# A change to a kernel

A Trainium2 kernel in raw Bass. Each change is traced through the code before it is run; then its result is given, and at the end why.

## The inputs

From the reference program:

~~~python
D_MODEL = 1024
BATCH = 1
SEQ = 256
DEPTH = 2
DEC_BATCH = 8
DEC_SEQ = 1
PAST_LEN = 256
PAGE_SIZE = 128
F32 = jnp.float32
EPS = 1e-6
POOL_WIDTH = D_MODEL // 4
POOL_GROUPS = 4
POOL_GROUP_WIDTH = POOL_WIDTH // POOL_GROUPS
POOL_WINDOWS = (2, 4, 8, 16)
POOL_PREV = max(POOL_WINDOWS) - 1
DIFF_HEADS = 4
DIFF_HEAD_DIM = D_MODEL // 16
DIFF_V_DIM = 2 * DIFF_HEAD_DIM
QK_WIDTH = DIFF_HEADS * 2 * DIFF_HEAD_DIM
ATTN_WIDTH = DIFF_HEADS * DIFF_V_DIM
Q_BLOCK = 128
SSM_WIDTH = D_MODEL // 4
SSM_GROUP_CH = 16
SSM_GROUPS = SSM_WIDTH // SSM_GROUP_CH
SSM_STATE = 64
DT_MIN = 0.001
DT_MAX = 0.1
IN_WIDTH = POOL_WIDTH + 2 * QK_WIDTH + ATTN_WIDTH + SSM_WIDTH
MIX_WIDTH = POOL_WIDTH + ATTN_WIDTH + SSM_WIDTH
NUM_BUCKETS = 32
MAX_EXACT = NUM_BUCKETS // 2
MAX_DISTANCE = 128
N_EXPERTS = 64
TOP_K = 8
N_EXPERT_GROUPS = 8
TOPK_GROUPS = 4
D_EXPERT = D_MODEL // 4
D_SHARED = D_EXPERT
ROUTED_SCALE = 2.5
kernel_name = 'hybrid_pool_diffattn_s5_moe_step'
~~~

The reference program's inputs, by name, type and shape:

~~~text
x_prompt: float32 [1, 256, 1024]
x_sample: float32 [8, 1, 1024]
cache_k: float32 [21, 2, 128, 4, 128]
cache_v: float32 [21, 2, 128, 4, 128]
state_pool: float32 [8, 2, 15, 256]
state_ssm_re: float32 [8, 2, 16, 64]
state_ssm_im: float32 [8, 2, 16, 64]
page_table: int32 [8, 2]
c_prompt: float32 [1, 1024]
c_sample: float32 [8, 1024]
rel_bias: float32 [32, 4]
w_ada: float32 [2, 1024, 6144]
b_ada: float32 [2, 6144]
norm1_g: float32 [2, 1024]
norm2_g: float32 [2, 1024]
final_g: float32 [1024]
w_in: float32 [2, 1024, 2048]
w_out: float32 [2, 1024, 1024]
pool_w: float32 [2, 4, 64, 64]
pool_scale: float32 [2, 256]
lam_q1: float32 [2, 64]
lam_k1: float32 [2, 64]
lam_q2: float32 [2, 64]
lam_k2: float32 [2, 64]
subln_g: float32 [2, 128]
ssm_a_re: float32 [2, 16, 64]
ssm_a_im: float32 [2, 16, 64]
ssm_log_dt: float32 [2, 16]
ssm_b_re: float32 [2, 16, 64, 16]
ssm_b_im: float32 [2, 16, 64, 16]
ssm_c_re: float32 [2, 16, 16, 64]
ssm_c_im: float32 [2, 16, 16, 64]
ssm_d: float32 [2, 256]
glu_w: float32 [2, 256, 256]
glu_b: float32 [2, 256]
router_w: float32 [2, 1024, 64]
router_bias: float32 [2, 64]
exp_w_gate: float32 [2, 64, 1024, 256]
exp_w_up: float32 [2, 64, 1024, 256]
exp_w_down: float32 [2, 64, 256, 1024]
shared_w_gate: float32 [2, 1024, 256]
shared_w_up: float32 [2, 1024, 256]
shared_w_down: float32 [2, 256, 1024]
~~~

## The kernel

This version passes the check below. Parts that the changes do not touch are left out, as marked.

~~~python
import math
import numpy as np
import concourse.bass as bass
from concourse import mybir
F32 = mybir.dt.float32
I32 = mybir.dt.int32
U32 = mybir.dt.uint32
ACT = mybir.ActivationFunctionType
ALU = mybir.AluOpType
AX = mybir.AxisListType
P = 128
D = 1024
KD = D // P
DEPTH = 2
NP_ = 256
NS = 8
T = NP_ + NS
NC = 1 + NS
EPS = 1e-6
POOL_W, HEADS, HD, VD = 256, 4, 64, 128
WINDOWS = (2, 4, 8, 16)
PREV = 15
IN_W = 2048
C_POOL, C_Q, C_K, C_V, C_U = 0, 2, 6, 10, 14
PROJ = IN_W // P
ORDER = [C_U, C_U + 1, *range(C_U)]
SG, SN, SCH = 16, 64, 16
SC = SG * SN // P
PAST, PAGE = 256, 128
PAGES = PAST // PAGE
ROWS = NS * HEADS * 2
NE, TOPK, NG, TOPG = 64, 8, 8, 4
PG = NE // NG
assert TOPK == 8 and PG == 8
SCALE_R = 2.5
SEG = 2048
ADA_SEGS, IN_SEGS, OUT_SEGS = 6 * D // 256, IN_W // 256, D // 256
WIDE_ADA, WIDE_IN = ADA_SEGS // 2, IN_SEGS // 2
ADA_FIRST = 4
ADA_IN = {ADA_FIRST: 5, ADA_FIRST + 1: 8, ADA_FIRST + 2: 11}
ADA_ATTN = ADA_FIRST + len(ADA_IN)
ADA_RING = ADA_ATTN + 1
ADA_LOAD = {ADA_FIRST: 1, ADA_FIRST + 1: 2, ADA_FIRST + 2: 3, ADA_FIRST + 3: 4}
WIDE_OUT = WIDE_IN + WIDE_ADA - ADA_RING
WIDE_SHARED = WIDE_OUT + 1
WIDE_FILLS = WIDE_SHARED + 1
NARROW_OUT = 2 * (ADA_RING - ADA_FIRST)
NARROW_SHARED = NARROW_OUT + OUT_SEGS - 1
NARROW_FILLS = NARROW_SHARED + 1
assert WIDE_FILLS % 2 == 0 and NARROW_FILLS % 2 == 0
B = 64
SPARE = T * TOPK // (B + 1)
BLOCKS = NE + SPARE
assert NE // 2 == SPARE == 32
SPARE_AT = [(9 * s + 2) % SPARE for s in range(SPARE)]
# ... lines 56 to 67 stand in the diff
SPARE_STEPS = [n for n in range(NSTEP) if STEPS[n] >= NE]
MAIN_DOWN = [[n for n in range(r, NSTEP, NDOWN) if STEPS[n] < NE] for r in range(NDOWN)]
TOP = 16384
PAD = 4096
assert BLOCKS * B < TOP and T * TOPK < PAD
NEG = -1e30
ROUND = 12582912.0
TWO_PI_A = 6.28125
TWO_PI_B = 2 * math.pi - 6.28125
R_BADA, R_N1, R_N2, R_PS, R_SD, R_GB, R_SUB, R_AR, R_AI = 0, 48, 56, 64, 66, 68, 70, 71, 79
R_ALL = R_AI + SC
BUCKET_COLS = NP_ + P + 1
K_ID = 0
K_INV = K_ID + P
K_T = K_INV + 2 * NP_
K_HALF = K_T + NP_
K_LOW = K_HALF + 2
K_CMB = K_LOW + NG * NG
K_M0 = K_CMB + NS * HEADS
K_M1 = K_M0 + 1
K_AB = K_M1 + 1
K_BKT = K_AB + NS
K_LAM = K_BKT + PAST + 1
K_ONE = K_LAM + 2 * DEPTH
K_BEFORE = K_ONE + P
K_FIRST = K_BEFORE + P
K_SPARE = K_FIRST + NE
K_DST = K_SPARE + NE
K_Y = K_DST + 3 * TOPK
K_SUM = K_Y + 1
K_END = K_SUM + 32
def shape_constants():
    c = np.zeros((P, K_END), np.float32)
    c[:, K_ID:K_ID + P] = np.eye(P)
    t = np.arange(NP_)
    for half in range(4):
        rows = slice(64 * (half % 2), 64 * (half % 2) + 64)
        cols = slice(K_INV + NP_ * (half // 2), K_INV + NP_ * (half // 2) + NP_)
        c[rows, cols] = 1.0 / np.minimum(WINDOWS[half], t + 1)
    c[:, K_T:K_T + NP_] = t
    for h in range(2):
        c[64 * h:64 * h + 64, K_HALF + h] = 1.0
    low = np.arange(NG)[None, :] < np.arange(NG)[:, None]
    c[:, K_LOW:K_LOW + NG * NG] = low.reshape(-1)
    row = np.arange(ROWS)
    c[row, K_CMB + row // 2] = 1.0
# ... lines 114 to 137 left out
    def __init__(self, sem, per_layer, first=0):
        self.sem, self.per_layer, self.first = sem, per_layer, first
    def by(self, layer, k):
        return layer * self.per_layer + self.first + k
# ... lines 142 to 145 left out
        self.eng, self.sem, self.made = eng, sem, 0
# ... lines 147 to 154 left out
def program(nc, a, out):
# ... lines 156 to 163 left out
    def placed(name, of, first, shape, dt):
        return nc.alloc_sbuf_tensor_at(name, shape, dt, offset=places[of] + 4 * first)
    def sem(name):
        return keep(nc.semaphore(name))
    def sig(name, per_layer):
        return Signal(sem(name), per_layer)
    cst = sb("cst", [P, K_END])
    xT = sb("xT", [P, KD, T])
    hT = sb("hT", [P, KD, T])
    projT = sb("projT", [P, PROJ, T])
    mixT = sb("mixT", [P, KD, T])
    wide = sb("wide", [P, 2, 2, SEG])
    narrow = sb("narrow", [P, 2, SEG])
    vbuf = sb("vbuf", [P, 4, PAGES, 512])
    kbuf = sb("kbuf", [P, 2, PAGES, 512])
    sinT = sb("sinT", [P, SC, NP_])
    cosT = sb("cosT", [P, SC, NP_])
# ... lines 181 to 184 left out
    scratch = sb("scratch", [P, 4224])
# ... lines 186 to 188 left out
    h0T = sb("h0T", [P, 2, NS, SC])
    dtall = sb("dtall", [P, SG])
    bst = sb("bst", [P, 2, SC, SCH])
    crow = sb("crow", [P, 2, 2, SN])
    bpad = sb("bpad", [P, 2, SC, 2, SCH])
# ... lines 194 to 206 left out
    rowsS = sb("rowsS", [NS, 14 * P])
# ... lines 208 to 210 left out
    decS = sb("decS", [P, PAGES, ROWS])
    prodm = sb("prodm", [P, NS, HEADS, 2])
    qk = sb("qk", [P, NS, HEADS])
    aps = sb("aps", [ROWS, NS])
    wself = sb("wself", [NS, NS * HEADS])
    sm = sb("sm", [P, 64])
    sp_ = sb("sp_", [P, 24, SC])
    i0 = sb("i0", [P, 2, SC, NS])
    i0t = sb("i0t", [P, 2, SC, NS])
    stF = sb("stF", [P, 2, SC])
    stS = sb("stS", [P, 2, NS, SC])
    strow = sb("strow", [P, 2, P])
    rstd = sb("rstd", [P, T])
    scr = sb("scr", [P, 3, NE])
    g1 = sb("g1", [P, 3, NG])
    rank = sb("rank", [P, 3, NG])
    t8 = sb("t8", [P, 3, 8])
    gsum = sb("gsum", [P, 3])
    ps = keep(nc.psum_tensor("ps", [P, 8, 512], F32))
    skew = nc.dram_tensor("skew", (HEADS * P * BUCKET_COLS,), F32, kind="Internal").ap()
    hrows = nc.dram_tensor("hrows", (T, D), F32, kind="Internal").ap()
    yrows_k = nc.dram_tensor("yrows_k", (T * TOPK, D), F32, kind="Internal").ap()
    sgate = nc.dram_tensor("sgate", (NS, TOPK), F32, kind="Internal").ap()
    ident = cst[:, K_ID:K_ID + P]
    ones = cst[:, K_ONE:K_ONE + P]
    half = cst[:, K_HALF:K_HALF + 2]
    kspare = hT[:, :, :].rearrange("p k t -> p (k t)")[:, 0:2 * PAGES * 512].rearrange("p (j g n) -> p j g n", j=2, g=PAGES)
    kpages = [kbuf[:, 0], kbuf[:, 1], kspare[:, 0], kspare[:, 1]]
    vpages = [vbuf[:, 0], vbuf[:, 1], vbuf[:, 2], vbuf[:, 3], *kpages]
    xrows = projT[:, :, :].rearrange("p a b -> p (a b)")[:, 0:4 * D].rearrange("p (a b) -> p a b", a=4)
    skews = scratch[:, 0:HEADS * BUCKET_COLS].rearrange("p (h i) -> p h i", h=HEADS)
    modrow = scratch[:, 0:1024].rearrange("p (a b) -> p a b", a=2)
    modrow_late = placed("modrow_late", "cosT", 0, [P, 4, 512], F32)
    prod = scratch[:, 0:1024].rearrange("p (g n) -> p g n", g=PAGES)
    sbuf_s = scratch[:, 0:1024].rearrange("p (n m k) -> p n m k", n=2, m=2)
    sbuf_p = scratch[:, 1024:2048].rearrange("p (n m k) -> p n m k", n=2, m=2)
    sbuf_w = scratch[:, 2048:2560].rearrange("p (n k) -> p n k", n=2)
    sbuf_w0 = scratch[:, 2560:2816]
    sbuf_wT = scratch[:, 2816:3840].rearrange("p (n k q) -> p n k q", n=2, k=2)
    vflat = vbuf[:, :, :, :].rearrange("p a g n -> p (a g n)")
    ang = vflat[:, 0:4 * 512].rearrange("p (a j t) -> p a j t", a=4, j=2)
    osq = vflat[:, 0:HEADS * T].rearrange("p (h t) -> p h t", h=HEADS)
    od = vflat[:, 2 * HEADS * T:2 * HEADS * T + 512]
    oroot = vflat[:, HEADS * T:HEADS * T + T]
    rot = scratch[:, 0:3072].rearrange("p (a j t) -> p a j t", a=6, j=2)
    hs = scratch[:, 3072:3072 + 4 * T].rearrange("p (r j t) -> p r j t", r=2, j=2)
# ... lines 257 to 264 stand in the diff
    relbs = placed("relbs", "mixT", HEADS * P, [32, NS, HEADS, 2], F32)
    relbw = mixT[0:32, :, :].rearrange("p a b -> p (a b)")[:, 0:HEADS * P].rearrange("p (h q) -> p h q", h=HEADS)
    span = 2 * (PREV + NP_)
    ue, win_a, win_b = (vflat[:, 2048 + n * span:2048 + (n + 1) * span].rearrange("p (c t) -> p c t", c=2) for n in range(3))
    pooled = mixT[:, 0:2, :]
    act_sh = scratch[:, 0:2 * T].rearrange("p (f t) -> p f t", f=2)
    scT = scratch[0:NE, 2 * T:3 * T]
    PICK = 3 * T
    pick_b = scratch[:, PICK:PICK + 3 * TOPK * BLOCKS].rearrange("p (t k b) -> p t k b", t=3, k=TOPK)
    ROW = PICK + 3 * TOPK * BLOCKS
    pick_a = [scratch[:, ROW:ROW + TOPK * B].rearrange("p (k r) -> p k r", k=TOPK),
              *(placed(f"pick_a{n}", "oT", TOPK * B * n, [P, TOPK, B], F32) for n in range(2))]
    order = placed("order", "bbT", 0, [P, 3, NE], F32)
    spare_upto = placed("spare_upto", "bbT", 3 * NE, [P, NE], F32)[:, :]
    spare_e = placed("spare_e", "bbT", 4 * NE, [P, SPARE], F32)[:, :]
    rank8 = placed("rank8", "bbT", 4 * NE + SPARE, [P, 3, TOPK], F32)[:, :, :]
# ... lines 281 to 296 stand in the diff
    idx_x = placed("idx_x", "decS", 0, [P, BLOCKS], U32)
    idx_y = placed("idx_y", "stS", 0, [P, BLOCKS], U32)
    spare_of = placed("spare_of", "prodm", 0, [P, SPARE], I32)
    spare_used = placed("spare_used", "decS", BLOCKS, [P, SPARE], I32)
    gk = placed("gk", "prodm", SPARE, [P, 3, TOPK], F32)
    gsel = placed("gsel", "qk", 0, [NS * TOPK, NS], F32)
    gflat = placed("gflat", "qk", NS, [NS * TOPK, 1], F32)
    shared_p = rowsP[:, :, :].rearrange("p a b -> p (a b)").rearrange("p (c t) -> p c t", c=KD)
# ... lines 305 to 311 stand in the diff
    beyond = cflat[:, 192:384].rearrange("p (t e) -> p t e", t=3)
    spares = cflat[:, 384:448]
    spare_row = cflat[:, 448:512]
    o8, b8, p8 = (cflat[:, 512 + 24 * n:536 + 24 * n].rearrange("p (t k) -> p t k", t=3) for n in range(3))
    idx_f = cflat[:, 592:592 + BLOCKS]
    spare_n, spare_m, when8 = (cflat[:, 1376 + 24 * n:1400 + 24 * n].rearrange("p (t k) -> p t k", t=3) for n in range(3))
    biased = cflat[:, 800:992].rearrange("p (t e) -> p t e", t=3)
    masked = cflat[:, 992:1184].rearrange("p (t e) -> p t e", t=3)
    pairs = cflat[:, 1184:1376].rearrange("p (t g e) -> p t g e", t=3, g=NG)
    pairs2 = cflat[:, 1376:1568].rearrange("p (t g e) -> p t g e", t=3, g=NG)
    g8 = cflat[:, 1568:1760].rearrange("p (t g e) -> p t g e", t=3, g=NG)
    start_loaded = sem("start_loaded")
    pages_loaded = sem("pages_loaded")
    start_ready = sem("start_ready")
    start_zeroed = sem("start_zeroed")
    start_copied_a = sem("start_copied_a")
    start_vector = sem("start_vector")
    start_silu = sem("start_silu")
    skew_moved = sem("skew_moved")
    wide_loaded = [sem("wide_loaded0"), sem("wide_loaded1")]
    narrow_loaded = [sem("narrow_loaded0"), sem("narrow_loaded1")]
    params_free = sem("params_free")
    N_FIRST, N_MID, N_LATE = 10, 8, 15
    params_first = sig("params_first", 16 * N_FIRST)
    params_mid = sig("params_mid", 16 * N_MID)
    params_late = sig("params_late", 16 * N_LATE)
    rows_turned = sig("rows_turned", 3)
    rows_copied, mag_in, crow_ready, lam_sums = sig("params_vector", 4).parts()
    c_turned = sig("c_turned", 1)
    bpad_ready = sig("bpad_ready", 1)
    b_turned = sig("b_turned", 1)
    cb_copied = sig("cb_copied", 2)
    dt_ready, mag_ready, lam_exp = sig("params_scalar", 3).parts()
    angle_ready = sig("angle_ready", 1 + SC // 2)
    sines_ready = sig("sines_ready", 1 + SC // 2)
    ada_loaded = [sig(f"ada_loaded{q}", 32) for q in range(ADA_FIRST)]
    x_part = sig("x_part", KD)
    ada_made = sig("ada_made", 12)
    ada_copied = sig("ada_copied", 12)
    ada_turned = sig("ada_turned", 12)
    ada_late = sig("ada_late", WIDE_ADA - ADA_FIRST)
    mod_ready = sig("mod_ready", 3)
    squares_1, squares_2 = sig("squares_1", KD), sig("squares_2", KD)
    sumsq = sig("sumsq", 2)
    sd_ready = sig("sd_ready", 2)
    h_scaled, h_ready = sig("h_scaled", 2 * KD), sig("h_ready", 2 * KD)
# ... lines 358 to 369 left out
    negmax = sig("negmax", 2 * HEADS)
    probs = sig("probs", 2 * HEADS)
    w_ready = sig("w_ready", 2 * HEADS)
    w_turned = sig("w_turned", 2 * HEADS)
    w_copied = sig("w_copied", 2 * HEADS)
    pv_made = sig("pv_made", HEADS)
    pv_copied = sig("pv_copied", HEADS)
    o_squared = sig("o_squared", 1)
    o_sd = sig("o_sd", 1)
    o_sums = sig("o_sums", 1)
    chosen_ready, sh_act, rows_ready, spare_ready, sh_added, gk_ready, gsel_ready, sam_added = \
        sig("route_vector", 8).parts()
    o_spread = sig("o_spread", HEADS)
    attn_mixed = sig("attn_mixed", HEADS)
    pool_prompt = sig("pool_prompt", 1)
    pool_made = sig("pool_made", 2)
    pool_mixed = sig("pool_mixed", 2)
    bu_first = sig("bu_first", SC // 2)
    bu_made = sig("bu_made", SC // 2)
    bu_used = sig("bu_used", SC // 2)
    hs_ready = sig("hs_ready", SC // 2)
    y_made = sig("y_made", SC // 2)
    gelu_ready, glu_gate = sig("ssm_scalar", 2).parts()
    pool_sample, st_ready, y_ready, ssm_mixed, dec_scored, dec_max, comb_ready, w32_ready, o_ready, o_root = \
        sig("mixer_vector", 10).parts()
    st_turned, glu_made = sig("ssm_tensor", 2).parts()
    st_copied = sig("st_copied", 1)
    out_made = sig("out_made", KD)
    out_added = sig("out_added", KD)
    logits = sig("logits", 1)
    scores_sig = sig("scores_sig", 1)
    scores_turned = sig("scores_turned", 1)
    places_made = sig("places_made", 1)
    picks_ready = sig("picks_ready", 3)
    table_made = sig("table_made", 3)
    sgate_moved = sig("sgate_moved", 32)
    htok_made = sig("htok_made", 6)
    htok_copied = sig("htok_copied", 6)
    hrows_stored = sig("hrows_stored", 48)
    sh_made = sig("sh_made", 2)
    sh_silu = sig("sh_silu", 1)
    sh_down = sig("sh_down", KD)
    sh_copied = sig("sh_copied", KD)
    out_first_used = sig("out_first_used", 1)
    out_last_used = sig("out_last_used", 1)
    raw_loaded = [sig(f"raw_loaded{r}", 16 * len(MAIN_RAW[r])) for r in range(NRAW)]
    down_loaded = [sig(f"down_loaded{r}", 16 * len(MAIN_DOWN[r])) for r in range(NDOWN)]
    spare_raw = [sig(f"spare_raw{r}", 16 * SPARE // 2) for r in range(2)]
    spare_down = [sig(f"spare_down{r}", 16 * SPARE // 2) for r in range(2)]
    x_gathered = [sig(f"x_gathered{r}", 16 * NSTEP // NX) for r in range(NX)]
    y_scattered = [sig(f"y_scattered{r}", 16 * NSTEP // NY) for r in range(NY)]
    x_turned = sig("x_turned", NSTEP)
    gu_made = sig("gu_made", NSTEP)
    silu_ready = sig("silu_ready", NSTEP)
    act_ready = sig("act_ready", NSTEP)
    act_turned = sig("act_turned", NSTEP)
    actT_ready = sig("actT_ready", NSTEP)
    down_made = sig("down_made", NSTEP)
    y_copied = sig("y_copied", NSTEP)
    y_loaded = [[sig(f"y_loaded{g}_{t}", 16) for t in range(2)] for g in range(4)]
    ysam_loaded = sig("ysam_loaded", 16)
    y_summed = sig("y_summed", 2)
    moe_turned = sig("moe_turned", KD)
    x_ready = sig("x_ready", 1)
    cache_stored = sem("cache_stored")
    stores = sem("stores")
    y_stored = sem("y_stored")
    N_STORE = 4 + 1 + 3 + NS + 2 + 2 * NS
    last = {k: sem("last_" + k) for k in ("turned", "copied")}
    vlink, alink, plink = sem("vector_link"), sem("scalar_link"), sem("pool_link")
    layer_stores = Signal(stores, 16 * N_STORE)
    def raw_at_step(layer, n):
        if STEPS[n] >= NE:
            o = SPARE_STEPS.index(n)
            return spare_raw[o % 2].sem, spare_raw[o % 2].by(layer, 16 * (o // 2 + 1))
        return raw_loaded[n % NRAW].sem, raw_loaded[n % NRAW].by(layer, 16 * (MAIN_RAW[n % NRAW].index(n) + 1))
    def down_at_step(layer, n):
        if STEPS[n] >= NE:
            o = SPARE_STEPS.index(n)
            return spare_down[o % 2].sem, spare_down[o % 2].by(layer, 16 * (o // 2 + 1))
        return down_loaded[n % NDOWN].sem, down_loaded[n % NDOWN].by(layer, 16 * (MAIN_DOWN[n % NDOWN].index(n) + 1))
    def gathered_at(layer, n):
        return x_gathered[n % NX].sem, x_gathered[n % NX].by(layer, 16 * (n // NX + 1))
    def scattered_at(layer, n):
        return y_scattered[n % NY].sem, y_scattered[n % NY].by(layer, 16 * (n // NY + 1))
    block = keep(nc.Block())
    def early_at(layer, q):
        return narrow if (layer, q) == (0, 2) else raw[EARLY_RAW[layer][q]]
    def modrow_at(q):
        if q < ADA_FIRST:
            return modrow[:, q % 2, :]
        return rowsP[:, 2 + q % 2, :] if q in ADA_IN else modrow_late[:, q % 4, :]
    def wide_at(layer, f):
        return wide_loaded[f % 2], 32 * (layer * (WIDE_FILLS // 2) + f // 2 + 1)
    def narrow_at(layer, f):
        return narrow_loaded[f % 2], 16 * (layer * (NARROW_FILLS // 2) + f // 2 + 1)
    def first_parameters(eng, layer, part=None):
        n0 = [0]
# ... lines 468 to 483 left out
        assert n0[0] == N_FIRST, n0
    def mid_parameters(eng, layer, part=None):
# ... lines 486 to 498 left out
        assert n0[0] == N_MID, n0
    def late_parameters(eng, layer, part=None):
# ... lines 501 to 516 left out
        assert n0[0] == N_LATE, n0
    @block.sync
    def _(sp):
# ... lines 520 to 536 left out
        def wide_fill(layer, f):
            ada, win = a["w_ada"][layer], a["w_in"][layer]
            wait_wide(layer, f)
            for j in range(2):
                if f == 0:
                    sp.dma_start(seg(wide[:, 0, j]), columns(win, ORDER[2 * j] // 2)).then_inc(wide_loaded[0], 16)
                elif f < WIDE_IN:
                    first = ORDER[4 * f] * P
                    assert ORDER[4 * f:4 * f + 4] == list(range(ORDER[4 * f], ORDER[4 * f] + 4))
# ... lines 546 to 553 left out
        def narrow_ada(layer, q):
# ... lines 555 to 560 left out
            for j in range(2):
                sp.dma_start(half_block(narrow[:, j]), block_columns(a["w_ada"][layer], q, j)).then_inc(narrow_loaded[j], 16)
# ... lines 563 to 572 left out
        for layer in range(DEPTH):
# ... lines 574 to 586 left out
            for f in range(OUT_SEGS - 1):
                if f < 2:
                    sp.wait_ge(ada_made.sem, ada_made.by(layer, ADA_RING))
                else:
                    sp.wait_ge(out_made.sem, out_made.by(layer, 2 * f))
                sp.dma_start(seg(narrow[:, f % 2]), columns(wout, f + 1)).then_inc(narrow_loaded[f % 2], 16)
            wait_wide(layer, WIDE_SHARED)
            for j, name in enumerate(("shared_w_gate", "shared_w_up")):
                sp.dma_start(seg(wide[:, 1, j]), a[name][layer].rearrange("(k p) n -> p k n", p=P)).then_inc(wide_loaded[1], 16)
            spare = [None, None]
            def spare_expert(b):
                spare[0] = sp.value_load(spare_of[0:1, b - NE:b - NE + 1], min_val=0, max_val=NE - 1)
                spare[1] = sp.value_load(spare_used[0:1, b - NE:b - NE + 1], min_val=0, max_val=1)
            def expert(v, b):
                if b < NE:
                    return v[NE * layer + b], None
                return v[NE * layer + spare[0]], spare[1]
            def gate_up(n):
                b = STEPS[n]
                if n == 0:
                    sp.wait_ge(attn_mixed.sem, attn_mixed.by(layer, HEADS))
                elif n == 1:
                    sp.wait_ge(ada_late.sem, ada_late.by(layer, WIDE_ADA - ADA_FIRST))
                    sp.wait_ge(ssm_mixed.sem, ssm_mixed.by(layer, 1))
                elif n == 2:
                    sp.wait_ge(out_first_used.sem, out_first_used.by(layer, 1))
                    sp.wait_ge(spare_ready.sem, spare_ready.by(layer, 1))
                elif n == 3:
                    sp.wait_ge(hrows_stored.sem, hrows_stored.by(layer, 48))
                elif n == 4:
                    sp.wait_ge(sh_made.sem, sh_made.by(layer, 2))
                else:
                    sp.wait_ge(gu_made.sem, gu_made.by(layer, n - NRAW + 1))
                loaded = raw_loaded[n % NRAW].sem
                if b >= NE:
                    spare_expert(b)
                    loaded = spare_raw[SPARE_STEPS.index(n) % 2].sem
                src, used = expert(a["exp_w_gate_up"].rearrange("l e p m -> (l e) p m"), b)
                sp.dma_start(raw[n % NRAW][:, :, :].rearrange("p j m -> p (j m)"), src, cond=used).then_inc(loaded, 16)
            def down(n):
                b = STEPS[n]
                if n == 0:
                    sp.wait_ge(out_last_used.sem, out_last_used.by(layer, 1))
                elif n == 1:
                    sp.wait_ge(out_made.sem, out_made.by(layer, KD))
                elif n == 2:
# ... lines 633 to 638 stand in the diff
                if b >= NE:
                    spare_expert(b)
                    loaded = spare_down[SPARE_STEPS.index(n) % 2].sem
                src, used = expert(a["exp_w_down"].rearrange("l e (p k) n -> (l e) p (k n)", p=P), b)
                sp.dma_start(dn[n % NDOWN][:, :, :].rearrange("p j n -> p (j n)"),
                             src, cond=used).then_inc(loaded, 16)
            gate_up(0)
            gate_up(1)
            sp.wait_ge(out_made.sem, out_made.by(layer, 2 * (OUT_SEGS - 1)))
            sp.dma_start(narrow[:, 1].rearrange("p (k n) -> p k n", k=2),
                         a["shared_w_down"][layer].rearrange("(k p) n -> p k n", p=P)).then_inc(narrow_loaded[1], 16)
            down(0)
            gate_up(3)
            down(1)
            gate_up(4)
# ... lines 654 to 664 stand in the diff
                if n >= PARAMS_STEP and layer + 1 < DEPTH:
                    two = range(2 * (n - PARAMS_STEP), 2 * (n - PARAMS_STEP) + 2)
                    first_parameters(sp, layer + 1, two)
                    mid_parameters(sp, layer + 1, [m - N_FIRST for m in two])
                    late_parameters(sp, layer + 1, [m - N_FIRST - N_MID for m in two])
            ytok_k = yrows_k.rearrange("(t k) n -> t k n", k=TOPK)
            def scattered(upto):
                for n in range(upto - NY + 1, upto + 1):
                    sp.wait_ge(*scattered_at(layer, n))
            def parts(g):
                scattered(PARTS_AFTER[g])
# ... lines 676 to 682 stand in the diff
                    sp.wait_ge(gu_made.sem, gu_made.by(layer, STEP_OF_RAW[3] + 1))
                    if layer + 1 < DEPTH:
                        sp.wait_ge(ada_made.sem, ada_made.by(layer + 1, 2))
                for t in range(2):
                    sp.dma_start(ypart[t][g][:, :, :],
                                 ytok_k[P * t:P * t + P, 2 * g:2 * g + 2, :]).then_inc(y_loaded[g][t].sem, 16)
            def next_ada(q):
                if layer + 1 < DEPTH:
                    sp.wait_ge(gu_made.sem, gu_made.by(layer, STEP_OF_RAW[EARLY_RAW[layer + 1][q]] + 1))
                    early_ada(layer + 1, q)
            parts(0)
            next_ada(0)
            next_ada(1)
            parts(1)
            next_ada(2)
            next_ada(3)
            parts(2)
            scattered(NSTEP - 1)
            sp.dma_start(ysam[:, :], yrows_k[TOPK * NP_:TOPK * T, :]).then_inc(ysam_loaded.sem, 16)
            parts(3)
        yrows = projT[:, :, :].rearrange("p a b -> p (a b)")[:, 0:3 * D].rearrange("p (a b) -> p a b", a=3)
        for t in range(3):
            sp.wait_ge(last["copied"], 2 * t + 2)
            dst, n = (out["y_prompt"][0, P * t:P * t + P, :], P) if t < 2 else (out["y_sample"][:, 0, :], NS)
            sp.dma_start(dst, yrows[0:n, t, :]).then_inc(y_stored, 16)
        sp.wait_ge(y_stored, 48)
    @block.gpsimd
    def _(pool):
        gp = nc.gpsimd
        def load(sem_, dst, src):
            pool.dma_start(dst, src, allow_slow_non_contiguous=True).then_inc(sem_, 16)
        chain = Links(pool, plink)
        gp.memset(poolw[:, :, :], 0.0).then_inc(start_zeroed, 1)
        gp.memset(w32[:, :, :, :], 0.0)
        gp.memset(skews[:, :, PAST + 1:], NEG)
        chain(gp.memset(scr[:, :, :], 0.0))
        pool.wait_ge(start_copied_a, 4)
        load(skew_moved, skew.rearrange("(h p i) -> p h i", h=HEADS, p=P), skews)
        gp.memset(placed("rowsS_all", "rowsS", 0, [P, 14 * P], F32)[:, :], 0.0)
        pool.wait_ge(skew_moved, 16)
        for h in range(HEADS):
            src = bass.AP(skew.tensor, h * P * BUCKET_COLS + P, [[BUCKET_COLS - 1, P], [1, NP_]])
            load(skew_moved, biasT[:, h, :], src)
        kc, vc = a["cache_k"], a["cache_v"]
        pt = sb("pt", [1, NS * PAGES], I32)
# ... lines 728 to 735 left out
        for layer in range(DEPTH):
# ... lines 737 to 748 left out
            chain(gp.tensor_copy(ue[:, :, PREV:], projT[:, C_POOL:C_POOL + 2, 0:NP_]))
# ... lines 750 to 762 left out
            pool.wait_ge(sines_ready.sem, sines_ready.by(layer, 1 + SC // 2))
# ... lines 764 to 784 left out
            store(out["k_sample"].rearrange("b l s h d -> l b (s h d)")[layer], rowsS[:, 512:1024])
            store(out["v_sample"].rearrange("b l s h d -> l b (s h d)")[layer], rowsS[:, 1024:1536])
            ps_o = out["pool_sample"].rearrange("b l t c -> l b t c")
            store(ps_o[layer, :, PREV - 1, :], rowsS[:, 1536:1792])
# ... lines 789 to 792 left out
            for r, name in enumerate(("ssm_re_prompt", "ssm_im_prompt")):
                store(out[name][0, layer].rearrange("(k g) n -> k (g n)", g=2), strow[SC * r:SC * r + SC, 0, :])
            for r, name in enumerate(("ssm_re_sample", "ssm_im_sample")):
                o = out[name].rearrange("b l (k g) n -> l b k (g n)", g=2)[layer]
                for b in range(NS):
                    store(o[b], strow[64 * r + SC * b:64 * r + SC * b + SC, 1, :])
            pool.wait_ge(stores, layer_stores.by(layer, 16 * st[0]))
            pool.sem_inc(cache_stored, 1)
            assert 16 * st[0] == layer_stores.per_layer, st
# ... lines 802 to 805 left out
            def gather(n):
                b = STEPS[n]
                pool.indirect_dma_start(xg[n % NX][:, :], None, hrows.rearrange("t (h d) -> (t h) d", h=2),
                                        bass.IndirectOffsetOnAxis(ap=idx_x[:, b:b + 1], axis=0),
                                        bounds_check=2 * T - 1, oob_is_err=False).then_inc(x_gathered[n % NX].sem, 16)
            def scatter(n):
                b = STEPS[n]
                pool.wait_ge(y_copied.sem, y_copied.by(layer, n + 1))
                pool.indirect_dma_start(yrows_k.rearrange("t (h d) -> (t h) d", h=2),
                                        bass.IndirectOffsetOnAxis(ap=idx_y[:, b:b + 1], axis=0), ytok[n % NY][:, :], None,
                                        bounds_check=2 * T * TOPK - 1, oob_is_err=False).then_inc(y_scattered[n % NY].sem, 16)
# ... lines 817 to 820 left out
            pool.wait_ge(spare_ready.sem, spare_ready.by(layer, 1))
            for n in range(4, NX):
                gather(n)
            for n in range(NSTEP):
                if n + NX < NSTEP:
                    pool.wait_ge(x_turned.sem, x_turned.by(layer, n + 1))
                    gather(n + NX)
# ... lines 828 to 835 left out
            scatter(NSTEP - 1)
        pool.wait_ge(stores, DEPTH * layer_stores.per_layer)
    @block.tensor
    def _(pe):
# ... lines 840 to 866 left out
        def sum_square(bank, parts, layer, k, done):
            pe.wait_ge(parts.sem, parts.by(layer, k + 1))
            ins = mm(ps[:, bank, 0:T], ones, hT[:, k, :], start=k == 0, stop=k == KD - 1, skip_group_check=True)
# ... lines 870 to 874 left out
        def ada(layer, q, bank):
# ... lines 876 to 878 left out
            elif q < ADA_RING:
                for j in range(2):
                    pe.wait_ge(*narrow_at(layer, 2 * (q - ADA_FIRST) + j))
                w = narrow
# ... lines 883 to 926 left out
        for layer in range(DEPTH):
# ... lines 928 to 930 left out
            def drive(p):
                if p >= 1:
                    W(bu_used, p)
                for j in range(2):
                    c = 2 * p + j
                    rows_ = slice(32 * (c % 4), 32 * (c % 4) + 32)
                    u = projT[rows_, C_U + c // 4, :]
# ... lines 938 to 968 left out
            def turn_rows(c0, t, bank):
                for h in range(HEADS):
                    ins = turn(ps[:, bank, P * h:P * h + P], projT[:, c0 + h, P * t:P * t + P], P)
                ins.then_inc(rows_made.sem, 1)
            def turn_samples(c0, n, bank):
                for k in range(n):
                    ins = turn(ps[0:NS, bank, P * k:P * k + P], projT[:, c0 + k, NP_:T], P)
                ins.then_inc(rows_made.sem, 1)
            for i, c in enumerate(ORDER):
# ... lines 978 to 986 left out
                for k in range(KD):
                    if i == 0:
                        W(h_ready, 1 + k)
                    ins = mm(ps[:, i % 2, 0:T], w[:, k, first:first + P], hT[:, k, :],
# ... lines 991 to 999 left out
                if i == 1:
                    W(crow_ready)
                    for r in range(2):
                        for t in range(2):
                            ins = turn(ps[:, 6, P * (2 * r + t):P * (2 * r + t) + P], crow2[:, r, t, :], P)
# ... lines 1005 to 1046 left out
            W(bu_used, SC // 2)
# ... lines 1048 to 1052 left out
            for c in range(2):
                ins = turn(ps[0:PREV, 0, P * c:P * c + P], projT[:, c, NP_ - PREV:NP_], P)
            ins.then_inc(rows_made.sem, 1)
            W(st_ready)
            turn(ps[0:2 * SC, 6, 0:P], stF[:, :, :].rearrange("p a b -> p (a b)"), P)
            turn(ps[:, 6, P:2 * P], stS[:, :, :, :].rearrange("p a b c -> p (a b c)"), P).then_inc(st_turned.sem, 1)
            for b in range(NS):
# ... lines 1060 to 1064 left out
                mm(ps[:, 2 + b % 2, :], selb[:, b, :], rowsS[:, 0:512], start=True, stop=True)\
# ... lines 1066 to 1087 left out
            def scores(n):
# ... lines 1089 to 1092 left out
                for m in range(2):
                    rows_ = slice(HD * m, HD * m + HD)
                    ins = mm(ps[:, 2 - 2 * i + m, 0:keys], projT[rows_, C_Q + h, P * i:P * i + P],
                             projT[rows_, C_K + h, 0:keys], start=True, stop=True, skip_group_check=True)
# ... lines 1097 to 1109 left out
            def decode_values(b):
# ... lines 1111 to 1115 left out
                if b == NS - 1:
                    ins = mm(ps[0:32, 5, :], wself[:, :], rowsS[:, 1024:1536], start=False, stop=True, skip_group_check=True,
# ... lines 1118 to 1120 left out
            def out_part(c, ks):
                s = c // 2
                w = (wide[:, WIDE_OUT % 2, 0] if s == 0 else narrow[:, (s - 1) % 2]).rearrange("p (k n) -> p k n", k=KD)
                for k in ks:
                    if c == 0 and k in out_order[4:]:
                        W(attn_mixed, k - 1)
                    ins = mm(ps[:, OUT_BANK[c % 4], 0:T], w[:, k, P * (c % 2):P * (c % 2) + P], mixT[:, k, :],
# ... lines 1128 to 1207 left out
            for k in range(KD):
                W(h_ready, KD + 1 + k)
                ins = mm(ps[0:NE, 5, 0:T], rw[:, k, :], hT[:, k, :], start=k == 0, stop=k == KD - 1)
# ... lines 1211 to 1213 left out
            for t in range(3):
                n = P if t < 2 else NS
                for g in range(2):
                    if 2 * t + g >= 2:
                        W(htok_copied, 2 * t + g - 1)
                    for k in range(4):
                        ins = turn(ps[0:n, (4, 7)[g], P * k:P * k + P], hT[:, 4 * g + k, P * t:P * t + n], P)
# ... lines 1221 to 1228 left out
            for f in range(4):
                w = wide[:, 1, f // 2].rearrange("p (k n) -> p k n", k=KD)
                for k in range(KD):
                    ins = mm(ps[:, f, 0:T], w[:, k, P * (f % 2):P * (f % 2) + P], hT[:, k, :], start=k == 0, stop=k == KD - 1)
# ... lines 1233 to 1254 left out
            w = narrow[:, 1].rearrange("p (k n) -> p k n", k=2)
            W(htok_copied, 6)
            for c in range(KD):
# ... lines 1258 to 1261 left out
                ins.then_inc(sh_down.sem, 1)
            def gate_up(n):
                W(x_turned, n + 1)
                pe.wait_ge(*raw_at_step(layer, n))
                w = raw[n % NRAW][:, :, :].rearrange("p j (k q s) -> p k s j q", k=KD, s=2)
# ... lines 1267 to 1271 left out
            def down(n):
                W(actT_ready, n + 1)
                pe.wait_ge(*down_at_step(layer, n))
                if n >= 2:
                    W(y_copied, n - 1)
                else:
                    W(sh_copied, KD)
                for j in range(2):
                    for h in range(2):
                        ins = mm(ps[64 * h:64 * h + 64, 5 + n % 2, :], actT[:, n % 2, 64 * j:64 * j + 64],
                                 dn[n % NDOWN][:, j, 512 * h:512 * h + 512], start=j == 0, stop=j == 1,
                                 skip_group_check=True, tile_position=(0, 64 * h))
                ins.then_inc(down_made.sem, 1)
# ... lines 1285 to 1287 left out
            for n in range(NSTEP):
                gate_up(n)
                if n >= 1:
                    down(n - 1)
# ... lines 1292 to 1298 left out
            down(NSTEP - 1)
# ... lines 1300 to 1321 left out
        for t in range(3):
            n = P if t < 2 else NS
            for g in range(2):
                for k in range(4):
                    ins = turn(ps[0:n, 1 + 2 * t + g, P * k:P * k + P], hT[:, 4 * g + k, P * t:P * t + n], P)
            ins.then_inc(last["turned"], 1)
    @block.scalar
    def _(se):
# ... lines 1330 to 1339 left out
        def square(parts, done, layer):
            for k in range(KD):
                se.wait_ge(parts.sem, parts.by(layer, k + 1))
                act_(hT[:, k, :], xT[:, k, :], ACT.Square).then_inc(done.sem, 1)
# ... lines 1344 to 1369 left out
        def shift(layer, first, c0):
            for k in range(KD):
                se.wait_ge(h_scaled.sem, h_scaled.by(layer, first + k + 1))
                act_(hT[:, k, 0:NP_], hT[:, k, 0:NP_], ACT.Identity, bias=modT[:, c0 + k, 0:1]).then_inc(h_ready.sem, 1)
# ... lines 1374 to 1390 left out
        for layer in range(DEPTH):
# ... lines 1392 to 1401 left out
            rows_to = [(rowsP[:, 0, :], ps[:, 7, :]), (rowsP[:, 1, :], ps[:, 7, :]), (rowsS[:, 0:512], ps[0:NS, 0, :]),
                       (rowsP[:, 2, :], ps[:, 7, :]), (rowsP[:, 3, :], ps[:, 1, :]), (rowsS[:, 512:1024], ps[0:NS, 0, :]),
                       (rowsS[:, 1024:1536], ps[0:NS, 7, :]), (rowsS[:, 1536:1792], ps[0:NS, 1, 0:256]),
# ... lines 1405 to 1408 left out
            for i, c in enumerate(ORDER):
                W(proj_made, i + 1)
                act_(projT[:, c, :], ps[:, i % 2, 0:T], ACT.Copy).then_inc(proj_copied.sem, 1)
# ... lines 1412 to 1427 left out
                elif i in (9, 10):
                    n = i - 9
                    W(pool_made, n + 1)
                    act_(mixT[:, n, :], ps[:, 7, 0:T], ACT.Copy, scale=pT[:, R_PS + n:R_PS + n + 1]).then_inc(pool_mixed.sem, 1)
# ... lines 1432 to 1440 left out
            act_(strow[0:2 * SC, 0, :], ps[0:2 * SC, 6, 0:P], ACT.Copy)
# ... lines 1442 to 1509 left out
            for k in range(KD):
                W(out_added, k + 1)
                act_(hT[:, k, :], xT[:, k, :], ACT.Square).then_inc(squares_2.sem, 1)
# ... lines 1513 to 1527 left out
            for c in range(KD):
                W(sh_down, c + 1)
# ... lines 1530 to 1532 left out
            W(spare_ready)
            for n in range(NSTEP):
                W(gu_made, n + 1)
                act_(silu[:, n % 2, :], ps[:, 2 + n % 2, 0:128], ACT.Silu).then_inc(silu_ready.sem, 1)
# ... lines 1537 to 1549 left out
        yrows = projT[:, :, :].rearrange("p a b -> p (a b)")[:, 0:3 * D].rearrange("p (a b) -> p a b", a=3)
# ... lines 1551 to 1556 left out
    def _(dve):
# ... lines 1558 to 1581 left out
        def norm_scale(A, B, done):
            if B is None:
                for k in range(KD):
                    stt(hT[:, k, :], xT[:, k, :], A[:, k:k + 1], rstd[:, :], ALU.mult, ALU.mult).then_inc(done, 1)
                return
            hs_ = hT[:, :, NP_:T]
# ... lines 1588 to 1590 left out
            for k in range(KD):
                stt(hT[:, k, 0:NP_], xT[:, k, 0:NP_], A[:, k, 0:1], rstd[:, 0:NP_], ALU.mult, ALU.mult).then_inc(done, 1)
# ... lines 1593 to 1599 left out
        def prepare_mid(layer):
            dve.wait_ge(rows_turned.sem, rows_turned.by(layer, 2))
            cp(h0T[:, :, :, :].rearrange("p a b c -> p (a b c)"), ps[:, 7, 0:P])
            for d in range(2):
                ins = cp(crow2[:, :, :, SN * d:SN * d + SN], crow[:, :, :, :])
# ... lines 1605 to 1614 left out
        def prepare_angle(layer):
            dve.wait_ge(rows_copied.sem, rows_copied.by(layer, 1))
            dve.wait_ge(dt_ready.sem, dt_ready.by(layer, 1))
            tt(S(3), pT[:, R_AI:R_AI + SC], S(0), ALU.mult)
            tt(S(1), pT[:, R_AR:R_AR + SC], S(0), ALU.mult).then_inc(mag_in.sem, 1)
# ... lines 1620 to 1629 left out
        def prepare_bc(layer):
# ... lines 1631 to 1634 left out
            tt(S(14), pT[:, R_AR:R_AR + SC], pT[:, R_AR:R_AR + SC], ALU.mult)
            chain(tt(S(15), pT[:, R_AI:R_AI + SC], pT[:, R_AI:R_AI + SC], ALU.mult))
# ... lines 1637 to 1639 left out
            tt(S(17), S(16), pT[:, R_AR:R_AR + SC], ALU.mult)
            tt(S(18), S(10), pT[:, R_AI:R_AI + SC], ALU.mult)
            tt(S(19), S(10), pT[:, R_AR:R_AR + SC], ALU.mult)
            chain(tt(S(20), S(16), pT[:, R_AI:R_AI + SC], ALU.mult))
# ... lines 1644 to 1647 left out
            wide_ = lambda s: s.unsqueeze(2).to_broadcast([P, SC, SCH])
# ... lines 1649 to 1652 left out
            tt(bb[:, 0], bpad[:, 0, :, 0, :], bpad[:, 0, :, 1, :], ALU.subtract)
            chain(tt(bb[:, 1], bpad[:, 1, :, 0, :], bpad[:, 1, :, 1, :], ALU.add))
            for r in range(2):
                for h in range(2):
                    ins = ts(bpad[:, r, :, h, :], bb[:, r], half[:, h:h + 1], None, ALU.mult)
            ins.then_inc(bpad_ready.sem, 1)
            wide_ = lambda s: s.unsqueeze(2).to_broadcast([P, SC, NS])
# ... lines 1660 to 1702 left out
        for layer in range(DEPTH):
# ... lines 1704 to 1723 left out
            def scan_states(p):
# ... lines 1725 to 1755 left out
                if p == SC // 2 - 1:
                    ins.then_inc(st_ready.sem, 1)
            def pool_samples():
                W(proj_copied, 4)
                for c in range(2):
                    ins = cp(ueS[:, c, :, PREV], projT[:, c, NP_:T])
# ... lines 1762 to 1770 left out
                tt(pooled[:, :, NP_:T], pooled[:, :, NP_:T], projT[:, 0:2, NP_:T], ALU.subtract).then_inc(pool_sample.sem, 1)
# ... lines 1772 to 1782 left out
            W(y_made, SC // 2)
            W(st_ready)
            for c in range(2):
                ins = stt(yv[:, c, :], projT[:, C_U + c, :], pT[:, R_SD + c:R_SD + c + 1], ps[:, 4 + c, 0:T], ALU.mult, ALU.add)
# ... lines 1787 to 1811 left out
            qs = projT[:, C_Q:C_Q + HEADS, NP_:T].rearrange("p h b -> p b h")
            ks = projT[:, C_K:C_K + HEADS, NP_:T].rearrange("p h b -> p b h")
# ... lines 1814 to 1816 left out
            for b in range(NS):
# ... lines 1818 to 1828 left out
                if b == 3:
                    W(glu_gate)
                    tt(mixT[:, 6:8, :], zv, gv, ALU.mult).then_inc(ssm_mixed.sem, 1)
# ... lines 1832 to 1867 left out
            for h in range(HEADS):
                W(o_spread, h + 1)
                stt(mixT[:, 2 + h, :], ps[:, SPREAD_BANK[h], 0:T], sm[:, 7:8], oT[:, h, :], ALU.mult, ALU.mult)\
# ... lines 1871 to 1880 left out
            def activate(n):
                W(silu_ready, n + 1)
                tt(act[:, n % 2, :], silu[:, n % 2, :], ps[:, 2 + n % 2, 128:256], ALU.mult).then_inc(act_ready.sem, 1)
            def copy_y(n):
                W(down_made, n + 1)
                if n >= NY:
                    dve.wait_ge(*scattered_at(layer, n - NY))
                cp(ytok[n % NY][:, :], ps[:, 5 + n % 2, :]).then_inc(y_copied.sem, 1)
            def copy_actT(n):
                W(act_turned, n + 1)
                cp(actT[:, n % 2, :], ps[:, 4, 0:P]).then_inc(actT_ready.sem, 1)
# ... lines 1892 to 1986 left out
            ts(spare_used[:, :], spare_e, float(NE), None, ALU.is_lt).then_inc(spare_ready.sem, 1)
            def turn_x(n):
# ... lines 1989 to 1991 left out
                for u in range(2):
                    for e in range(2):
                        ins = v.transpose(xTs[n % 2][64 * e:64 * e + 64, :, u, :],
                                          xg[n % NX][64 * u:64 * u + 64, 256 * e:256 * e + 256].rearrange("p (k j) -> p k j", k=KD))
# ... lines 1996 to 2037 left out
            for n in range(NSTEP):
# ... lines 2039 to 2042 left out
                if n + 2 < NSTEP:
                    turn_x(n + 2)
                else:
                    sum_parts(n + 2 - NSTEP, 0)
# ... lines 2047 to 2065 left out
            copy_y(NSTEP - 1)
# ... lines 2067 to 2096 left out
def side_by_side(gate, up):
    halves = [np.asarray(w).reshape(DEPTH, NE, P, SEG) for w in (gate, up)]
# ... lines 2099 to 2114 left out
~~~

## The check

Each version is built for the chip and then run in the instruction-level simulator with its race detector on. The run must end, and the outputs must be finite and agree with the reference within bounds. A version can fail by a data race, a semaphore race, a deadlock, NaN or inf, wrong values, a read of memory that it has not written, or a refusal by the build. The simulator fills memory that was never written with NaN and refuses most reads of bytes that still belong to an earlier tile.

## Change 1, to the kernel above

~~~diff
--- before.py
+++ after.py
@@ -56,12 +56,12 @@
 STEPS = [b for e in range(NE) for b in ([e, NE + SPARE_AT.index(e // 2)] if e % 2 == 1 else [e])]
 assert sorted(STEPS) == list(range(BLOCKS))
 NSTEP = len(STEPS)
-NRAW, NDOWN, NX, NY = 5, 4, 8, 4
+NRAW, NDOWN, NX, NY = 5, 5, 7, 4
 STEP_OF_RAW = [max(range(r, NSTEP, NRAW)) for r in range(NRAW)]
 assert STEP_OF_RAW == [95, 91, 92, 93, 94]
 EARLY_RAW = [[1, 2, 3, 4], [2, 3, 4, 0]]
 PARTS_AFTER = [NSTEP - TOPK + 2 * g + 1 for g in range(TOPK // 2)]
-assert STEP_OF_RAW[1] <= PARTS_AFTER[0] + 2 and [n % NDOWN for n in range(NSTEP - NDOWN, NSTEP)] == list(range(NDOWN))
+assert STEP_OF_RAW[1] <= PARTS_AFTER[0] + 2 and [n % NDOWN for n in range(NSTEP - NDOWN, NSTEP)] == [1, 2, 3, 4, 0]
 OUT_BANK, SPREAD_BANK = [5, 7, 0, 1], [2, 3, 4, 6]
 PARAMS_STEP, PREP_STEP = 16, 40
 MAIN_RAW = [[n for n in range(r, NSTEP, NRAW) if STEPS[n] < NE] for r in range(NRAW)]
@@ -257,8 +257,8 @@
     yv = scratch[:, 3072:3072 + 2 * T].rearrange("p (a t) -> p a t", a=2)
     zv = scratch[:, 3072 + 2 * T:3072 + 4 * T].rearrange("p (a t) -> p a t", a=2)
     gv = yv
-    bb = scratch[:, 3072:3328].rearrange("p (r k c) -> p r k c", r=2, k=SC)
-    crow2 = scratch[:, 3328:3840].rearrange("p (r t n) -> p r t n", r=2, t=2)
+    bb = scratch[:, 3328:3584].rearrange("p (r k c) -> p r k c", r=2, k=SC)
+    crow2 = scratch[:, 3584:4096].rearrange("p (r t n) -> p r t n", r=2, t=2)
     pe64 = mixT[0:ROWS, 2:5, :].rearrange("p k t -> p (k t)")[:, 0:PAST + 1]
     comb = mixT[0:ROWS, 2:5, :].rearrange("p k t -> p (k t)")[:, 2 * T:2 * T + NS * HEADS]
     selb = oT[0:NS, :, :].rearrange("p a b -> p (a b)")[:, 0:NS * P].rearrange("p (b q) -> p b q", b=NS)
@@ -281,16 +281,16 @@
     kept = placed("kept", "rowsS", 0, [P, 3, NE], F32)[:, :, :]
     gate_of = placed("gate_of", "rowsS", 3 * NE, [P, TOPK, NE], F32)[:, :, :]
     spare_is = scratch[:, PICK:PICK + SPARE * NE].rearrange("p (o e) -> p o e", o=SPARE)
-    silu, act, actT = (scratch[:, PICK + 256 * n:PICK + 256 * n + 256].rearrange("p (n f) -> p n f", n=2) for n in range(3))
+    silu, act, actT = (scratch[:, SEG + 256 * n:SEG + 256 * n + 256].rearrange("p (n f) -> p n f", n=2) for n in range(3))
     raw_at = [("vbuf", 0), ("kbuf", 0), ("wide", 0), ("projT", 0), ("wide", 2 * SEG)]
     raw = [placed(f"raw{n}", of, first, [P, 2, SEG], F32) for n, (of, first) in enumerate(raw_at)]
     raw[2] = wide[:, 0]
-    down_at = [("narrow", 0), ("mixT", 0), ("narrow", SEG), ("hT", 0)]
+    down_at = [("narrow", 0), ("mixT", 0), ("narrow", SEG), ("hT", 0), ("scratch", 0)]
     dn = [placed(f"dn{n}", of, first, [P, 2, D], F32) for n, (of, first) in enumerate(down_at)]
     dn[2] = narrow[:, 1].rearrange("p (j n) -> p j n", j=2)
     xg = [placed(f"xg{n}", "cosT", 512 * n, [P, 512], F32) if n < 4 else
-          placed(f"xg{n}", "scratch", PICK + 768 + 512 * (n - 4), [P, 512], F32) if n < 6 else
-          placed(f"xg{n}", "rowsS", (TOPK + 3) * NE + 512 * (n - 6), [P, 512], F32) for n in range(NX)]
+          placed(f"xg{n}", "scratch", SEG + 768, [P, 512], F32) if n == 4 else
+          placed(f"xg{n}", "rowsS", (TOPK + 3) * NE + 512 * (n - 5), [P, 512], F32) for n in range(NX)]
     xTs = [placed(f"xTs{n}", "oT", 512 * n, [P, KD, 2, 32], F32) for n in range(2)]
     ytok = [placed(f"ytok{n}", "rowsP", 512 * n, [P, 512], F32) for n in range(NY)]
     htok = placed("htok", "projT", 0, [P, 3, D], F32)
@@ -305,7 +305,7 @@
     shared_s = i0t[:, 0]
     ysum = [placed(f"ysum{t}", "cosT", D * t, [P, D], F32) for t in range(2)]
     ysam = placed("ysam", "rowsP", 0, [NS * TOPK, D], F32)
-    ypart_at = [("kbuf", 0), ("kbuf", SEG), ("narrow", 0), ("mixT", 0), ("narrow", SEG), ("hT", 0), ("projT", 0), ("projT", SEG)]
+    ypart_at = [("kbuf", 0), ("kbuf", SEG), ("narrow", SEG), ("mixT", 0), ("narrow", 0), ("hT", 0), ("projT", 0), ("projT", SEG)]
     ypart = [[placed(f"ypart{t}{g}", *ypart_at[2 * g + t], [P, 2, D], F32) for g in range(4)] for t in range(2)]
     cflat = cosT[:, :, :].rearrange("p a b -> p (a b)")
     chosen = cflat[:, 0:192].rearrange("p (t e) -> p t e", t=3)
@@ -633,6 +633,9 @@
                     sp.wait_ge(sh_down.sem, sh_down.by(layer, KD))
                 elif n == 3:
                     sp.wait_ge(sh_made.sem, sh_made.by(layer, 2))
+                elif n == 4:
+                    sp.wait_ge(sh_down.sem, sh_down.by(layer, KD))
+                    sp.wait_ge(spare_ready.sem, spare_ready.by(layer, 1))
                 else:
                     sp.wait_ge(down_made.sem, down_made.by(layer, n - NDOWN + 1))
                 loaded = down_loaded[n % NDOWN].sem
@@ -654,11 +657,12 @@
             down(3)
             gate_up(2)
             down(2)
-            for n in range(NRAW, NSTEP + 2):
+            down(4)
+            for n in range(NRAW, NSTEP + 1):
                 if n < NSTEP:
                     gate_up(n)
-                if n - 2 >= NDOWN:
-                    down(n - 2)
+                if n - 1 >= NDOWN:
+                    down(n - 1)
                 if n == PARAMS_STEP and layer + 1 < DEPTH:
                     sp.wait_ge(params_free, layer + 1)
                     sp.wait_ge(cache_stored, layer + 2)
@@ -676,7 +680,7 @@
                 if g == 0:
                     sp.wait_ge(gu_made.sem, gu_made.by(layer, STEP_OF_RAW[1] + 1))
                 elif g == 1:
-                    sp.wait_ge(down_made.sem, down_made.by(layer, NSTEP - 2))
+                    sp.wait_ge(down_made.sem, down_made.by(layer, NSTEP - 3))
                 elif g == 2:
                     sp.wait_ge(down_made.sem, down_made.by(layer, NSTEP))
                 else:
~~~

### Trace

1. The diff, hunk by hunk.
 - Constants: `NDOWN` 4 to 5, `NX` 8 to 7, and the assertion on the last `n % NDOWN` values is restated. Every list and semaphore sized by `NDOWN` or `NX` is touched.
 - `bb` moves to scratch 3328..3584, `crow2` to 3584..4096.
 - `silu, act, actT` move from `PICK` (792) to `SEG` (2048). `down_at` gains scratch 0. `xg` is re-placed: 4 in cosT, 1 in scratch, 2 in rowsS.
 - `ypart_at` swaps `("narrow", 0)` and `("narrow", SEG)`.
 - `down(n)` on the sync queue gains an `n == 4` branch with waits on `sh_down` and `spare_ready`.
 - The load loop issues `down(4)` up front, then `down(n - 1)` instead of `down(n - 2)`.
 - `parts(1)` waits for `NSTEP - 3` downs instead of `NSTEP - 2`.

2. Constants against assertions. Steps 91..95 modulo 5 give 1, 2, 3, 4, 0, so the new assertion holds. `STEP_OF_RAW` depends on `NRAW` only, unchanged. `MAIN_DOWN` is built by `range(r, NSTEP, NDOWN)`, and `down_loaded` has per-layer total `16 * len(MAIN_DOWN[r])`, which stays exact for five slots.

3. Scratch layout of the step loop. dn4 holds 2 × 1024 floats, 0..2048. silu, act and actT take 2048..2816, xg4 takes 2816..3328, bb 3328..3584, crow2 3584..4096, inside 4224. No two overlap. The rowsS slots start at 11 × 64 = 704 and end at 1728, below 1792; `gate_of` ends at 704.

4. Does dn4's first load overwrite something live? Below it lie `act_sh` (0..528), `scT` (528..792) and `pick_b`/`spare_is` from 792. `down(4)` waits `sh_down.by(layer, KD)`, which follows the PE's reads of the shared activations. It also waits `spare_ready`, raised by the `spare_used` instruction that ends the routing work. In the old layout gathers 4 and 5 wrote 1560..2584, over the same pick tables, behind that same `spare_ready`. The exact last pick reader stands in left-out lines; the printed waits show no gap.

5. xg4 now covers 2816..3328, over the tail of `pick_b` (ends 3096) and the head of `pick_a[0]` (3096..3608). `pool.wait_ge(spare_ready.sem, ...)` stands before `for n in range(4, NX)`, so gather 4 is behind it. Closed by that line.

6. Load order. For n = 5 only `gate_up(5)` goes out; n = 6 gives `gate_up(6)`, `down(5)`; n = 96 gives `down(95)`. Each of 0..95 is issued once. `down(5)` waits `down_made` for 1, the down(0) that held slot 0. `down(50)` waits 46, which is down(45) in slot 0. `gate_up(n)` waits `gu_made` n − 4; the PE reaches gate_up(n − 5) after down(n − 7), whose data was issued long before. No cycle there. Spare loads of equal parity are six steps apart, more than the five slots, so a shared `spare_down` semaphore has its earlier load consumed first.

7. `ypart` for g = 1 now uses narrow SEG (dn2, last step 92) and mixT (dn1, last step 91); 93 downs completed covers both. g = 2 uses narrow 0 (dn0, last step 95) and hT (dn3, step 93), behind all 96. Right.

8. modrow (scratch 0..1024) of the next layer against dn4, last read in down(94). Old silu occupied 792..1048, so the passing code's modrow copies for odd q (512..1024) already had to come after the final activations. The PE reads dn4 in down(94) before down(95), and matmuls complete in program order by the Trainium skill's TensorE page. The position of the early ada on the PE is in left-out lines, so this closes only to that extent.

9. `NX = 7` in the semaphore bookkeeping. The untouched line is `x_gathered = [sig(f"x_gathered{r}", 16 * NSTEP // NX) for r in range(NX)]`. With 8 the value was 1536 // 8 = 192, exactly twelve gathers a slot. With 7 it is 1536 // 7 = 219, not a multiple of 16. Real gathers per layer: 96 = 7 × 13 + 5, so slots 0..4 get 14 (count 224) and slots 5 and 6 get 13 (count 208). Does the second layer's base then still fit?

10. Layer 0: `by(0, k)` is k. For n = 5, the wait is 16 and gather 5 brings slot 5 to 16. For n = 89 (slot 5, 89 // 7 = 12) the wait is 208, met by the thirteenth. For n = 95 (slot 4, 13) it is 224. Layer 0 runs through.

11. Layer 1, slots 0..4. `gathered_at(1, 0)` asks 219 + 16 = 235. The counter stands at 224 and the first gather takes it to 240, so the wait ends, though the threshold lies at 11 of that gather's 16 increments. The Trainium skill's DMA page says only the full 16 means all data landed, so on the chip this wait would be too weak. With the increment posted as one 16 it would hold.

12. Layer 1, slot 5. `gathered_at(1, 5)` asks 219 + 16 × (5 // 7 + 1) = 235. The counter stands at 208 after layer 0; gather 5 brings it to 224. Another gather on slot 5 is needed, which is gather 12. Can it be issued earlier? In the pool loop, n = 5 runs `pool.wait_ge(x_turned.sem, x_turned.by(layer, 6))` and then `gather(n + NX)` = gather(12). `x_turned` reaches six only when turn_x(5) has run. Its wait line falls in the left-out 1989..1991, but `gathered_at` is the only printed helper for `x_gathered`, and turn_x reads `xg[n % NX]`. So turn_x(5) waits for 235, and gather(12), the only increment that could supply it, waits for turn_x(5).

13. Slot 6 has the same shortfall (224 against 235). No other printed line raises `x_gathered`. The PE's `W(x_turned, n + 1)` in gate_up(5) then can never pass, and gu_made, the downs, scatters and sync loads stop as well. `DEPTH` is 2, so layer 1 is always run.

14. Weighing. The buffer moves, new waits and the ypart swap agree with their printed guards. The certain fault is the rounded per-layer total: in layer 1 the vector queue's turn_x(5) and the pool queue's gather(12) wait on each other on every schedule. The weak 235 threshold of slots 0..4 comes slightly earlier, but is only a possible report if partial DMA increments are modelled. The forecast is a stop at the sixth gather step of the second layer.

Verdict before the run: it deadlocks (chance of passing: 3 in 100).

### Result

The version failed with a semaphore race.

~~~text
SemaphoreRace: DVE (I-18057) waits for semaphore $217 x_gathered0 >= 235, which can be met part-way through Pool (I-6194) (incremented it to 240): on hardware the wait may pass before all of it has landed.
~~~

## Trying a fix

Steps 9 and 11 found it: `x_gathered0 >= 235` is 219 + 16, while layer 0 leaves 224 and layer 1's first gather reaches 240. `NX = 7` set off the rounded total. Each slot needs 16 times its own gather count; `y_scattered` still divides exactly.

~~~diff
--- before.py
+++ after.py
@@ -417,5 +417,5 @@
     spare_raw = [sig(f"spare_raw{r}", 16 * SPARE // 2) for r in range(2)]
     spare_down = [sig(f"spare_down{r}", 16 * SPARE // 2) for r in range(2)]
-    x_gathered = [sig(f"x_gathered{r}", 16 * NSTEP // NX) for r in range(NX)]
+    x_gathered = [sig(f"x_gathered{r}", 16 * len(range(r, NSTEP, NX))) for r in range(NX)]
     y_scattered = [sig(f"y_scattered{r}", 16 * NSTEP // NY) for r in range(NY)]
     x_turned = sig("x_turned", NSTEP)
~~~

Slots 0 to 4 now total 224 and slots 5 and 6 total 208, so layer 1 begins at the true counts: its first waits ask 240 and 224, each met only by a whole gather. That also closes the shortfall behind the deadlock of step 12. No semaphore or buffer is added. The remaining risk is a fault in layer 1 or at the layer boundary that the message hid, such as dn4 against left-out users of scratch. Chance of passing: 86 in 100.

The patched version passed the check.

The pass confirms that per-slot totals of 224 and 208 suit both layers, and no fault hidden behind the message showed; the patched version was not run on a chip. The patch cures the fault. It adds no wait and gives up no part of the change. The buffer moves, the new waits and the load order passed together with it; none was run alone.

## Why change 1 failed

The deciding rule is in the Trainium skill's DMA page: a DMA's engines finish independently, so only the full 16 means that all data has landed. A chip could therefore read partly stale rows of `xg[0]` in layer 1. Before the change `NX = 8` divided the 96 steps exactly, so the rounded division gave the true total. The stop at slot 5 follows from the code's arithmetic together with the wait of turn_x, which stands in left-out lines; no run reached it. Slot 6 has the same shortfall.

The trace in hindsight. Step 14 went wrong, on a fact step 11 already held. Step 11 set the threshold inside one gather's increments and cited the page; step 14 then called it "only a possible report if partial DMA increments are modelled" and ranked the slot 5 stop first. The check does look for semaphore races, and slot 0's wait in layer 1 belongs to gather(0), ahead of turn_x(5) in the vector queue, so it is met before the stop.

The stop of steps 12 and 13 follows from the same line. It is absent from the patched version, where slots 5 and 6 first ask 208 + 16 = 224 in layer 1, which their first gather supplies.

The patched version keeps the buffer moves, the load order and the `ypart` swap, and its pass does not contradict steps 3 to 8.

To carry over. When a ring's depth changes, recount every per-layer semaphore total built by dividing steps by that depth: a total that differs from the slot's real increments shifts the next layer's thresholds, and a DMA threshold that can be met part-way through one transfer's 16 is a race, which may be met before a later hang from the same total.
